# A change to a kernel

A Trainium2 kernel in raw Bass. Each change is traced through the code before it is run; then its result is given, and at the end why.

## The inputs

From the reference program:

~~~python
D_MODEL = 1024
BATCH = 1
SEQ = 1024
DEPTH = 1
BLOCK = 128
FOX_HEADS = 8
FOX_HD = 64
SWA_HEADS = 8
SWA_KV = 2
SWA_HD = 64
WINDOW = 128
POOL_WINDOWS = (2, 4, 8, 16)
POOL_GROUPS = 4
POOL_GW = 128
POOL_W = POOL_GROUPS * POOL_GW
CONV_W = 512
CONV_K = 31
N_BRANCH = 4
PEER_HEADS = 8
PEER_DQ = 256
N_KEYS = 128
N_EXPERTS = N_KEYS * N_KEYS
PEER_TOPK = 16
PEER_CHUNK = 128
LN_EPS = 1e-5
ALPHA = (2 * DEPTH) ** 0.25
BETA = (8 * DEPTH) ** -0.25
IN_SIZES = (FOX_HEADS * FOX_HD, FOX_HEADS * FOX_HD, FOX_HEADS * FOX_HD, FOX_HEADS,
            SWA_HEADS * SWA_HD, SWA_KV * SWA_HD, SWA_KV * SWA_HD,
            POOL_W, 2 * CONV_W, N_BRANCH * D_MODEL)
D_IN = 3 * FOX_HEADS * FOX_HD + FOX_HEADS + SWA_HEADS * SWA_HD + 2 * SWA_KV * SWA_HD + POOL_W + 2 * CONV_W + N_BRANCH * D_MODEL
kernel_name = "fox_pool_conv_swa_peer_deepnorm_hybrid"
_drawn_inputs = setup_inputs
def setup_inputs(seed: int = 0) -> dict:
    key = jax.random.key(seed)
    ks = jax.random.split(key, 32)
    n = lambda k, shape: jax.random.normal(k, shape, jnp.float32)
    L, D = DEPTH, D_MODEL
    return {
        "x": n(ks[0], (BATCH, SEQ, D)),
        "w_in": n(ks[1], (L, D, D_IN)) * D ** -0.5,
        "b_f": 3.0 + 0.5 * n(ks[2], (L, FOX_HEADS)),
        "swa_sinks": 0.5 * n(ks[3], (L, SWA_HEADS)),
        "pool_w": n(ks[4], (L, POOL_GROUPS, POOL_GW, POOL_GW)) * POOL_GW ** -0.5,
        "pool_scale": 1.0 + 0.1 * n(ks[5], (L, POOL_W)),
        "dw_w": n(ks[6], (L, CONV_K, CONV_W)) * CONV_K ** -0.5,
        "dw_b": 0.02 * n(ks[7], (L, CONV_W)),
        "conv_ln_g": 1.0 + 0.1 * n(ks[8], (L, CONV_W)),
        "conv_ln_b": 0.02 * n(ks[9], (L, CONV_W)),
        "p_fox": n(ks[10], (L, FOX_HEADS * FOX_HD, D)) * (FOX_HEADS * FOX_HD) ** -0.5 * BETA,
        "p_swa": n(ks[11], (L, SWA_HEADS * SWA_HD, D)) * (SWA_HEADS * SWA_HD) ** -0.5 * BETA,
        "p_pool": n(ks[12], (L, POOL_W, D)) * POOL_W ** -0.5 * BETA,
        "p_conv": n(ks[13], (L, CONV_W, D)) * CONV_W ** -0.5 * BETA,
        "w_out": n(ks[14], (L, D, D)) * D ** -0.5 * BETA,
        "ln1_g": 1.0 + 0.1 * n(ks[15], (L, D)),
        "ln1_b": 0.02 * n(ks[16], (L, D)),
        "peer_wq": n(ks[17], (L, D, PEER_HEADS * PEER_DQ)) * D ** -0.5,
        "peer_k1": n(ks[18], (L, N_KEYS, PEER_DQ // 2)) * (PEER_DQ // 2) ** -0.5,
        "peer_k2": n(ks[19], (L, N_KEYS, PEER_DQ // 2)) * (PEER_DQ // 2) ** -0.5,
        "peer_u": n(ks[20], (L, N_EXPERTS, D)) * D ** -0.5,
        "peer_v": n(ks[21], (L, N_EXPERTS, D)) * BETA,
        "ln2_g": 1.0 + 0.1 * n(ks[22], (L, D)),
        "ln2_b": 0.02 * n(ks[23], (L, D)),
    }
def setup_inputs(seed=0):
    import zlib
    import numpy as np
    out = dict(_drawn_inputs(seed))
    spreads = {}
    factors = {'swa_sinks': 3.414, 'dw_b': 3.362, 'conv_ln_b': 4.731, 'ln2_b': 2.923}
    for name, (base, spread) in spreads.items():
        noise = np.random.default_rng([zlib.crc32(name.encode()), seed]).standard_normal(out[name].shape)
        drawn = base * np.exp(spread * noise) if base else spread * noise
        out[name] = __import__('jax').numpy.asarray(drawn.astype(out[name].dtype))
    for name, factor in factors.items():
        out[name] = (out[name] * factor).astype(out[name].dtype)
    return out
~~~

## The kernel

This version passes the check below. Parts that the changes do not touch are left out, as marked.

~~~python
from contextlib import ExitStack
from dataclasses import dataclass
import concourse.bass as bass
from concourse import mybir
import numpy as np
ALU = mybir.AluOpType
ACT = mybir.ActivationFunctionType
AX = mybir.AxisListType
F32 = mybir.dt.float32
F16 = mybir.dt.float16
BF16 = mybir.dt.bfloat16
U32 = mybir.dt.uint32
P = 128
D = 1024
T = 1024
KD = D // P
H = 8
HD = 64
CK = 31
NB = 4
TOPK = 16
NKEY = 128
# ... lines 23 to 38 left out
B_ALL = 30
ITEMS = 32
NR = 5
LATE = 4
NROW = 2 * NSEL * NSP - NSEL
NT = 136
@dataclass(frozen=True)
class Group:
    first: bool
    t0: int
    n: int
    nh: int
    @property
    def w(self):
        return self.n // self.nh
    @property
    def c0(self):
        return self.t0 // P
    @property
    def nc(self):
        return self.n // P
    def halves(self):
        return [(h, self.w * h) for h in range(self.nh)]
GA = Group(True, 0, 256, 1)
GB = Group(False, 256, 768, 2)
def spans_of(total, counts):
    out, at = [], total
    for k in counts:
        end = at + k
        if k:
            end = min(end, (at // P + 1) * P)
        out.append((at, end))
# ... lines 71 to 77 stand in the diff
FILL_STEPS = [s for s in range(N_UNIT_B + 2 + 2 * (GB.nc + 1)) if s >= N_UNIT_B or s % 4 != 3]
FILL = 2 * (ITEMS - EARLY)
assert len(FILL_STEPS) == FILL
R_PROJ, R_ATT, R_MERGE = PROJ_ROWS[-1][1], ATT_ROWS[-1][1], MERGE_ROWS[-1][1]
def gelu_points(spans):
    return {i: (b - NSEL) // (2 * NSEL) for i, (a, b) in enumerate(spans) if a < b and b % (2 * NSEL) == NSEL}
def mm3(pe, out, a_hi, a_lo, b_hi, b_lo, first, last):
    pe.matmul(out, a_hi, b_hi, start=first, stop=False)
    pe.matmul(out, a_hi, b_lo, start=False, stop=False)
    return pe.matmul(out, a_lo, b_hi, start=False, stop=last)
def row_at(n):
    c = min(n // (2 * NSEL), HYB)
    return c, n - 2 * NSEL * c + NSEL * (c == HYB)
def row_tile(M, n):
    slot = ROW_SLOT[n]
    return M["ring"][:, slot, :] if slot < NR else M["late_rows"][slot - NR]
def gather_rows(nc, pool, M, A, a, b):
    for n in range(a, min(b, NROW)):
        c, r = row_at(n)
        e = r % NSEL
        if r == 0:
            pool.wait_ge(M["chosen"], c + 1)
        if ROW_AFTER[n] is not None:
            pool.wait_ge(M["used"], ROW_AFTER[n] + 1)
        nc.gpsimd.indirect_dma_start(
            row_tile(M, n), None, A["u" if r < NSEL else "v"],
            bass.IndirectOffsetOnAxis(ap=M["idx"][:, c, e:e + 1], axis=0)).then_inc(M["landed"][ROW_SLOT[n]], 16)
# ... lines 105 to 108 left out
def use_rows(nc, dve, M, a, b):
    hid, gg, acc, used = M["hid"], M["gg"], M["acc"], M["used"]
    for n in range(a, b):
# ... lines 112 to 121 left out
        src = row_tile(M, n)
        dve.wait_ge(M["landed"][ROW_SLOT[n]], 16 * ROW_TURN[n])
        if r < NSEL:
            nc.vector.tensor_tensor_reduce(src, src, x1, 1.0, 0.0, ALU.mult, ALU.add,
                                           hid[:, c % 2, e:e + 1]).then_inc(used, 1)
        elif e < 2:
            nc.vector.tensor_scalar(acc[:, e, :], src, hid[:, c % 2, e:e + 1], None, ALU.mult).then_inc(used, 1)
        else:
            dve.wait_ge(used, n - 1)
            nc.vector.scalar_tensor_tensor(acc[:, e % 2, :], src, hid[:, c % 2, e:e + 1], acc[:, e % 2, :],
                                           ALU.mult, ALU.add).then_inc(used, 1)
        if r == 2 * NSEL - 1:
            dve.drain()
            nc.vector.tensor_tensor(acc[:, 0, :], acc[:, 0, :], acc[:, 1, :], ALU.add)
            dve.drain()
            nc.vector.scalar_tensor_tensor(x1, x1, ALPHA, acc[:, 0, :], ALU.mult, ALU.add)
            dve.drain()
def layer_norm(nc, dve, M, row):
# ... lines 140 to 147 left out
    nc.vector.tensor_scalar(rs[:, 1:2], mv[:, 1:2], EPS, None, ALU.add)
# ... lines 149 to 152 left out
    nc.vector.tensor_scalar(rs[:, 0:1].bitcast(U32), rs[:, 2:3].bitcast(U32), -1.0, ROOT_GUESS, ALU.mult, ALU.add)
    dve.drain()
    for _ in range(3):
        nc.vector.scalar_tensor_tensor(rs[:, 2:3], rs[:, 0:1], rs[:, 1:2], rs[:, 0:1], ALU.mult, ALU.mult)
        dve.drain()
        nc.vector.scalar_tensor_tensor(rs[:, 0:1], rs[:, 2:3], 1.5, rs[:, 0:1], ALU.add, ALU.mult)
        dve.drain()
    return nc.vector.scalar_tensor_tensor(row, row, rs[:, 0:1], shift, ALU.mult, ALU.add)
# ... lines 161 to 166 left out
    assert nums == list(range(nums[0], nums[-1] + 1))
    with nc.Block() as block:
        @block.sync
        def _(sp):
            sp.sem_clear(range(nums[0], nums[-1] + 1))
def project(nc, ctx, M, A, g):
    sem = lambda n: stage_semaphore(nc, M, "project_" + n)
    n, t0, nh = g.n, g.t0, g.nh
    PO, QS, QF, KF, KS, VF, VS = (M[k] for k in "PO QS QF KF KS VF VS".split())
    xh, xl, hc, cacc, wp, pa, pb, rs, fz = (M[k] for k in "xh xl hc cacc wp pa pb rs fz".split())
    ps, cv = M["ps"], M["chan"]
    sq = [pa[:, 0:n], pb[:, 0:n]]
    xf = M["yq"][:, 0:KD * n].rearrange("p (k t) -> p k t", k=KD)
    yT_pool, yT_conv = M["yT_pool"], M["yT_conv"]
    wf = [M["ring"][:, i, :].rearrange("p (k c) -> p k c", k=KD) for i in range(3)]
    NP = len(wp)
    depth = 4 // nh
    dst = ([QF[:, i, :] for i in range(4)] + [KF[:, i, :] for i in range(4)] + [PO[:, i, :] for i in range(4)]
           + [QS[:, i, :] for i in range(4)] + [QF[:, i, :] for i in range(4)] + [KF[:, i, :] for i in range(4)]
           + [KS] + [VF[:, i, :] for i in range(4)] + [VS])
    w_in = [sem(f"w_in{i}") for i in range(3)]
    w_st = [sem(f"w_stored{i}") for i in range(3)]
    x_in = [sem(f"x_in{i}") for i in range(2)]
    c_in = sem("consts_in")
    x_hi, x_lo = sem("x_hi"), sem("x_lo")
# ... lines 192 to 198 stand in the diff
    conv_hi = sem("conv_hi")
    win, pool_mm, pool_hi, pool_lo = sem("windows"), sem("pool_mm"), sem("pool_hi"), sem("pool_lo")
    d_pool = sem("d_pool")
    iota_in = sem("keys_iota_in")
    S = {"exp_in": sem("exp_in"), "exp_out": sem("exp_out"), "sc_free": sem("sc_free"),
         "scores_in": sem("scores_in"), "scores_at": lambda o: 32}
    f_in, f_abs, f_exp, f_ln, f_z = (sem(n) for n in "f_in f_abs f_exp f_ln f_sig".split())
# ... lines 206 to 211 stand in the diff
    def bank(b, half):
        return (b % depth) * nh + half
    def pool_bank(gr):
        return ps[:, 4 + 2 * (gr % 2):4 + 2 * (gr % 2) + nh, 0:g.w]
    @block.sync
    def _(sp):
        for i in range(2):
            sp.dma_start(xf[:, 4 * i:4 * i + 4, :], A["x_t"][:, 4 * i:4 * i + 4, t0:t0 + n]).then_inc(x_in[i], 16)
        if g.first:
            for b in range(3):
                sp.dma_start(wf[b], A["w_t"][b]).then_inc(w_in[b], 16)
        else:
            for b in range(NP):
                sp.dma_start(wp[b][:], A["w_pairs"][b]).then_inc(w_in[b], 16)
        for to, src in M["const_loads"]:
            sp.dma_start(to, src).then_inc(c_in, 16)
        if not g.first:
            for i in range(2):
                sp.dma_start(M["sco"][i], A["scores"][i]).then_inc(S["scores_in"], 16)
            sp.dma_start(M["iota"], A["iota"]).then_inc(iota_in, 16)
        if g.first:
            for b in range(B_ALL):
                sp.wait_ge(w_ready, b + 1)
                if b + 3 < B_ALL:
                    sp.dma_start(wf[b % 3], A["w_t"][b + 3]).then_inc(w_in[b % 3], 16)
# ... lines 237 to 239 left out
        else:
# ... lines 241 to 243 left out
            for b in range(NP, NU):
                sp.wait_ge(unit_done, nh * (b - NP + 1))
                src = A["w_pairs"][b] if b < B_ALL else A["s_pairs"][b - B_ALL][:, :, 0:KD, :]
                sp.dma_start(wp[b % NP][:], src).then_inc(w_in[b % NP], 16)
# ... lines 248 to 253 left out
    def _(act):
# ... lines 255 to 269 left out
        def pool_high(gr):
            act.wait_ge(pool_mm, gr + 1)
            for half, o in g.halves():
                ins = act.activation(yT_pool[:, gr, o // P:(o + g.w) // P, 0, :],
                                     pool_bank(gr)[:, half, :].rearrange("p (b c) -> p b c", c=P),
                                     ACT.Copy, scale=cv[:, 3, gr:gr + 1])
# ... lines 276 to 295 left out
        act.wait_ge(c_in, NCONST)
# ... lines 297 to 299 left out
        for b in range(B_ALL):
            if b == 16:
                act.wait_ge(h_done, 4)
# ... lines 303 to 305 left out
            if b in (5, 11) and not g.first:
                gate_exps(act, M, S, b // 6)
# ... lines 308 to 311 left out
            if b == 7:
                act.wait_ge(evac, 8 * nh)
                for gr in range(4):
                    act.activation(KF[:, gr, :], KF[:, gr, :], ACT.Sigmoid).then_inc(sig, 1)
            if b == 23:
                pool_high(0)
                pool_high(1)
        for b in range(B_ALL, NU):
            evacuate(b)
        pool_high(2)
        pool_high(3)
        for gr in range(4):
            act.wait_ge(centred, gr + 1)
            if gr >= 2:
                act.wait_ge(sq_used, gr - 1)
            act.activation(sq[gr % 2], cacc[:, gr, :], ACT.Square).then_inc(squared, 1)
        act.wait_ge(sq_used, 4)
        for half, o in g.halves():
            ins = act.activation(rs[:, o:o + g.w], ps[:, 6 + half, 0:g.w], ACT.Sqrt, bias=M["eps"][:, 0:1])
        ins.then_inc(std, 1)
        for gr in range(4):
            act.wait_ge(normed, gr + 1)
            act.activation(cacc[:, gr, :], cacc[:, gr, :], ACT.Silu, scale=cv[:, 1, gr:gr + 1],
                           bias=cv[:, 2, gr:gr + 1]).then_inc(silu, 1)
        for gr in range(4):
            act.wait_ge(silu, gr + 1)
            act.activation(yT_conv[:, gr, :, 0, :], cacc[:, gr, :].rearrange("p (a b) -> p a b", b=P),
# ... lines 339 to 344 stand in the diff
        if g.first:
            for b in range(B_ALL):
                s = b % NP
                pool.wait_ge(w_scaled, b + 1)
                nc.gpsimd.tensor_tensor(wp[s][:, 1], wf[b % 3], wp[s][:, 0], ALU.subtract).then_inc(w_ready, 1)
                if b == 4:
# ... lines 351 to 357 stand in the diff
            out = ps[:, bank(b, half), :]
            w_hi, w_lo = wp[b % NP][:, 0], wp[b % NP][:, 1]
            if b < B_T or b >= B_ALL:
                tok = slice(o, o + g.w)
                for k in range(KD):
                    if b == 0 and half == 0:
                        pe.wait_ge(x_lo, k + 1)
                    m = mm3(pe, out[:, 0:g.w], w_hi[:, k, :], w_lo[:, k, :], xh[:, k, tok], xl[:, k, tok],
                            k == 0, k == KD - 1)
            else:
                for q in range(g.w // P):
                    tok = slice(o + P * q, o + P * q + P)
                    for k in range(KD):
                        m = mm3(pe, out[:, P * q:P * q + P], xh[:, k, tok], xl[:, k, tok],
                                w_hi[:, k, :], w_lo[:, k, :], k == 0, k == KD - 1)
            m.then_inc(unit_done, 1)
        def mix_windows(gr):
            pe.wait_ge(win, gr + 1)
            for half, o in g.halves():
                m = pe.matmul(pool_bank(gr)[:, half, :], M["pw"][:, gr, :], PO[:, gr, o:o + g.w], start=True, stop=True)
            m.then_inc(pool_mm, 1)
        def decay_sums():
            pe.wait_ge(f_lo, 1)
            for half, o in g.halves():
                tok = slice(o, o + g.w)
                for k in range(KD):
                    m = mm3(pe, ps[0:H, 4 + half, 0:g.w], M["fwh"][:, k, :], M["fwl"][:, k, :], xh[:, k, tok],
                            xl[:, k, tok], k == 0, k == KD - 1)
            m.then_inc(f_mm, 1)
        for b in range(B_ALL):
            if g.first:
                pe.wait_ge(w_ready, b + 1)
            else:
                pe.wait_ge(w_in[b % NP], 16 * (b // NP + 1))
            for half, o in g.halves():
                if b >= depth:
                    pe.wait_ge(evac, nh * (b - depth) + half + 1)
                unit(b, half, o)
            if b == 22:
                mix_windows(0)
                mix_windows(1)
            if b == 11:
                decay_sums()
        for b in range(B_ALL, NU):
            pe.wait_ge(w_in[b % NP], 16 * (b // NP + 1))
            for half, o in g.halves():
                pe.wait_ge(evac, nh * (b - depth) + half + 1)
                unit(b, half, o)
# ... lines 406 to 412 stand in the diff
                m = pe.matmul(ps[:, 4 + half, 0:g.w], M["mean_w"][:], cacc[:, gr, o:o + g.w], start=gr == 0, stop=gr == 3)
        m.then_inc(mean_mm, 1)
        for gr in range(4):
            pe.wait_ge(squared, gr + 1)
            for half, o in g.halves():
                m = pe.matmul(ps[:, 6 + half, 0:g.w], M["mean_w"][:], sq[gr % 2][:, o:o + g.w], start=gr == 0, stop=gr == 3)
            m.then_inc(sq_used, 1)
    @block.vector
    def _(dve):
        steps = iter(() if g.first else PROJ_ROWS)
        def rows():
            for a, b in [next(steps, (0, 0))]:
                use_rows(nc, dve, M, a, b)
        def decay():
            negc, mid = pa[0:H, 16:16 + n], spare[0:H].bitcast(BF16)[:, 0:n]
            ones, tok = spare[0:H, 0:n], slice(t0, t0 + n)
            dve.wait_ge(f_ln, 1)
            nc.vector.scalar_tensor_tensor(fz, fz, 0.0, fts, ALU.min, ALU.subtract).then_inc(f_z, 1)
            nc.vector.memset(ones, 1.0).then_inc(f_z, 1)
            dve.wait_ge(f_z, 2)
            nc.vector.tensor_tensor_scan(fts, ones, fz, 0.0, ALU.mult, ALU.add).then_inc(f_z, 1)
            dve.wait_ge(f_z, 3)
            if g.first:
                nc.vector.tensor_copy(M["clast"][0:H], fts[:, n - 1:n])
                nc.vector.tensor_scalar(negc, fts, -1.0 / SC, None, ALU.mult)
            else:
                nc.vector.tensor_scalar(negc, fts, M["clast"][0:H], -1.0 / SC, ALU.add, ALU.mult)
# ... lines 440 to 443 left out
            dve.drain()
            nc.vector.tensor_copy(mid, fts)
            dve.drain()
            nc.vector.tensor_copy(c72[32:32 + H, tok], mid)
            nc.vector.tensor_tensor(c72[64:64 + H, tok], fts, mid, ALU.subtract)
            dve.drain()
        nc.vector.memset(M["mean_w"][:], 1.0 / 512)
        if g.first:
            nc.vector.memset(M["eps"][:], EPS)
            nc.vector.memset(hc[:, :, 0:CK - 1], 0.0)
            nc.vector.memset(pa[:, 0:16], 0.0)
            nc.vector.memset(pb[:, 0:16], 0.0)
            nc.vector.memset(M["c72"], 0.0)
        else:
            nc.vector.tensor_copy(hc[:, :, 0:CK - 1], M["halo_conv"])
            nc.vector.memset(pb[:, 0:16], 0.0)
        for k in range(KD):
            dve.wait_ge(x_hi, k + 1)
            nc.vector.tensor_tensor(xl[:, k, :], xf[:, k, :], xh[:, k, :], ALU.subtract).then_inc(x_lo, 1)
        dve.wait_ge(c_in, NCONST)
        if g.first:
            masks = M["masks"]
            nc.vector.tensor_copy(M["ident_b"], masks[:, 384:512])
            nc.vector.tensor_copy(M["fox_mask"], masks[:, 256:384])
            nc.vector.tensor_copy(M["swa_mask"], masks[:, 0:256])
# ... lines 469 to 494 stand in the diff
        taps(0, 8)
        decay()
        dve.wait_ge(evac, nh * 12)
        m = 0
        if g.first:
            nc.vector.tensor_copy(M["halo_pool"], PO[:, :, n - 16:n])
            dve.drain()
        for gr in range(4):
            bufs = [pa, pb]
            if not g.first:
                nc.vector.tensor_copy(pa[:, 0:16], M["halo_pool"][:, gr, :])
            nc.vector.tensor_copy(pa[:, 16:], PO[:, gr, :]).then_inc(d_pool, 1)
            m += 1
            for s in range(gr + 1):
                src, to, k = bufs[s % 2], bufs[(s + 1) % 2], 2 ** s
                dve.wait_ge(d_pool, m)
                nc.vector.tensor_tensor(to[:, k:], src[:, k:], src[:, 0:16 + n - k], ALU.add).then_inc(d_pool, 1)
                m += 1
            R = bufs[(gr + 1) % 2]
            dve.wait_ge(d_pool, m)
            at = 16 if g.first else 0
            if g.first:
                nc.vector.tensor_tensor(M["p16"][:], R[:, 16:32], M["rc"][:, gr, :], ALU.mult).then_inc(d_pool, 1)
                m += 1
            ins = nc.vector.scalar_tensor_tensor(PO[:, gr, at:], R[:, 16 + at:], 0.5 ** (gr + 1), PO[:, gr, at:],
# ... lines 520 to 523 left out
            ins.then_inc(win, 1)
            dve.wait_ge(win, gr + 1)
            if g.first and gr < 3:
                nc.vector.memset(pb[:, 0:16], 0.0)
                nc.vector.memset(pa[:, 0:16], 0.0)
                dve.drain()
        taps(8, 20)
        def pool_low(gr):
            dve.wait_ge(pool_hi, gr + 1)
            for half, o in g.halves():
                q = slice(o // P, (o + g.w) // P)
                ins = nc.vector.scalar_tensor_tensor(
                    yT_pool[:, gr, q, 1, :], pool_bank(gr)[:, half, :].rearrange("p (b c) -> p b c", c=P),
                    cv[:, 3, gr:gr + 1], yT_pool[:, gr, q, 0, :], ALU.mult, ALU.subtract)
            ins.then_inc(pool_lo, 1)
        if g.first:
            pool_low(0)
            pool_low(1)
            taps(20, CK)
        else:
            taps(20, CK)
            pool_low(0)
            pool_low(1)
            for _ in range(3):
                rows()
        pool_low(2)
# ... lines 550 to 556 stand in the diff
                part = cacc[:, gr, o:o + g.w]
                ins = nc.vector.tensor_tensor(part, part, ps[:, 4 + half, 0:g.w], ALU.subtract)
            ins.then_inc(centred, 1)
        for _ in range(4):
            rows()
        dve.wait_ge(std, 1)
        nc.vector.reciprocal(rs[:], rs[:])
        dve.drain()
        for gr in range(4):
            nc.vector.tensor_tensor(cacc[:, gr, :], cacc[:, gr, :], rs[:], ALU.mult).then_inc(normed, 1)
        for _ in range(2):
            rows()
        for gr in range(4):
            dve.wait_ge(conv_hi, gr + 1)
            nc.vector.tensor_tensor(yT_conv[:, gr, :, 1, :], cacc[:, gr, :].rearrange("p (a b) -> p a b", b=P),
                                    yT_conv[:, gr, :, 0, :], ALU.subtract)
        for a, b in steps:
            use_rows(nc, dve, M, a, b)
def attention(nc, ctx, M, A, g):
    sem = lambda n: stage_semaphore(nc, M, "attention_" + n)
    n_tok, t0, c0, ncn = g.n, g.t0, g.c0, g.nc
    ps, ident = M["ps"], M["ident"]
    QF, QS, c72 = M["QF"], M["QS"], M["c72"]
    sb, pt, nb, rsum, zeros = (M[n] for n in "sb pt nb rsum zeros".split())
    yT_fox, yT_swa = M["yT_fox"], M["yT_swa"]
    xh, xl = M["xh"], M["xl"]
# ... lines 583 to 624 left out
        sem(n) for n in "swa_scores swa_max swa_exp swa_den swa_pv swa_y".split())
# ... lines 626 to 681 left out
    def _(pool):
        if not g.first:
            gather_rows(nc, pool, M, A, R_PROJ + NR, R_ATT + NR)
# ... lines 685 to 770 left out
    def _(pe):
        def scores(u):
# ... lines 773 to 778 left out
            qs = QF[lo:lo + HD, j, q * P:q * P + P]
# ... lines 780 to 790 left out
        def turn(k):
# ... lines 792 to 798 left out
            elif kind == "y":
                _, j, q = groups[k]
                m = pe.transpose(bank[:, 0:P], QF[:, j, q * P:q * P + P], ident[:])
# ... lines 802 to 868 left out
        def swa_scores(n):
            N = n + c0
            k0 = P if N == 0 else 0
            for h in range(H):
                r, j = h // 4, h % 4
                lo = r * HD
                at = ps[:, h // 2, 256 * (h % 2):256 * (h % 2) + 256]
                pe.matmul(at[:, k0:], M["slope"][:, h, :], M["swa_mask"][:, k0:], start=True, stop=False)
                for c, w, tile, off in keys_at((N - 1) * P + k0, (N + 1) * P):
                    o = c - (N - 1) * P
                    m = pe.matmul(at[:, o:o + w], QS[lo:lo + HD, j, n * P:n * P + P],
# ... lines 880 to 913 left out
    def _(dve):
        steps = iter(() if g.first else ATT_ROWS)
        def rows():
            for a, b in [next(steps, (0, 0))]:
                use_rows(nc, dve, M, a, b)
# ... lines 919 to 948 left out
        def finish(u):
# ... lines 950 to 955 left out
            nc.vector.tensor_scalar(QF[:, j, c:c + HD], pv_bank(u),
# ... lines 957 to 968 left out
        for u in range(NU + 3):
            if u < NU:
# ... lines 971 to 976 left out
                nc.vector.tensor_tensor_reduce(
                    sb[u % 3][:, 0:W], ps[:, b0:b0 + 2, :].rearrange("p a b -> p (a b)")[:, 0:W],
                    zeros[:, 0:W], -SC, 3e38, ALU.add, ALU.min, nb[:, u % 4:u % 4 + 1]).then_inc(s_read, 1)
# ... lines 980 to 988 left out
            rows()
# ... lines 990 to 1012 left out
        for n in range(ncn + 1):
            if n < ncn:
# ... lines 1015 to 1017 left out
                nc.vector.tensor_tensor(M["wden"][:], M["wrs"][:], M["es"][:], ALU.add)
# ... lines 1019 to 1029 left out
            rows()
        for a, b in steps:
            use_rows(nc, dve, M, a, b)
def merge(nc, ctx, M, A, g):
    sem = lambda n: stage_semaphore(nc, M, "merge_" + n)
# ... lines 1035 to 1096 left out
    def _(pool):
        if not g.first:
            gather_rows(nc, pool, M, A, R_ATT + NR, R_MERGE + NR)
# ... lines 1100 to 1174 left out
    def _(dve):
        steps = iter(() if g.first else MERGE_ROWS)
        def rows(half=None):
            a, b = now
            mid = a + (b - a) // 2
            use_rows(nc, dve, M, *((a, b) if half is None else ((a, mid), (mid, b))[half]))
# ... lines 1181 to 1191 left out
        for i in range(ITEMS):
# ... lines 1193 to 1202 left out
            rows(0)
            if b:
# ... lines 1205 to 1207 left out
                ins = nc.vector.tensor_tensor(mT[m % 2], mT[m % 2], tmp, ALU.add)
# ... lines 1209 to 1214 left out
            rows(1)
        merged_low(KD - 1)
        dve.wait_ge(ln_in, 16)
        for c in range(g.nc):
# ... lines 1219 to 1222 left out
            rows(0)
            dve.drain()
            dve.wait_ge(mix, c + 1)
            nc.vector.scalar_tensor_tensor(x1, ps[:, 4 * (c % 2):4 * (c % 2) + 2, :].rearrange("p a b -> p (a b)"),
                                           RWS, xin[c % 2], ALU.mult, ALU.add).then_inc(summed, 1)
            dve.drain()
            layer_norm(nc, dve, M, x1)
            rows(1)
# ... lines 1231 to 1237 left out
def score_row(pe, M, i, s_out, s_mm, quarters=False):
# ... lines 1239 to 1250 left out
def choose(nc, dve, M, S, sco, c, o, k0, k1):
    cand, v16, ix, top, pos, posf, gx, gsum, iota = (M[n] for n in "cand v16 ix top pos posf gx gsum iota".split())
    idx, gg, pick = M["idx"], M["gg"], M["pick"]
    sc = sco.rearrange("p (b n) -> p b n", n=NKEY)
    oh = sco.rearrange("p (e a) -> p e a", a=16)
# ... lines 1256 to 1259 left out
    for k in range(k0, k1):
        if k < 16:
            if k == 0:
                dve.wait_ge(S["scores_in"], S["scores_at"](o))
# ... lines 1264 to 1280 left out
        elif k < 83:
            v = v16[:].rearrange("p (h s) a -> p h s a", s=2)
            va, vb = v[:, :, 0, :], v[:, :, 1, :]
            if k == 80:
                nc.vector.tensor_tensor(cand[:, :, 0:16], vb, va[:, :, 0:1].to_broadcast([P, H, 16]), ALU.add)
            elif k == 81:
                for h in range(H):
                    nc.vector.tensor_tensor(
                        cand[:, h, 16:72].rearrange("p (a b) -> p a b", b=8),
                        v16[:, 2 * h, 1:8].rearrange("p (a o) -> p a o", o=1).to_broadcast([P, 7, 8]),
                        v16[:, 2 * h + 1:2 * h + 2, 0:8].to_broadcast([P, 7, 8]), ALU.add)
            else:
                nc.vector.tensor_tensor(cand[:, :, 72:80], va[:, :, 8:16], vb[:, :, 0:1].to_broadcast([P, H, 8]),
                                        ALU.add)
# ... lines 1295 to 1315 left out
        elif k == 123:
            nc.vector.tensor_tensor(gx[:].rearrange("p (h k) -> p h k", h=H), top[:],
                                    top[:, :, 0:1].to_broadcast([P, H, TOPK]), ALU.subtract).then_inc(S["exp_in"], 1)
# ... lines 1319 to 1326 left out
        elif k == 125:
# ... lines 1328 to 1330 left out
            nc.vector.tensor_scalar(posf[:, 0, :], posf[:, 0, :], -1.0, 0.0, ALU.add, ALU.max)
            nc.vector.tensor_tensor(posf[:, 1, :], posf[:, 1, :], posf[:, 2, :], ALU.subtract)
            dve.drain()
        elif k == 126:
            nc.vector.tensor_tensor(posf[:, 0, :], posf[:, 0, :], posf[:, 2, :], ALU.add)
            nc.vector.tensor_tensor(posf[:, 1, :], posf[:, 1, :], posf[:, 3, :], ALU.add)
# ... lines 1337 to 1349 left out
        elif k in (129, 132):
            s = (k - 129) // 3
            ins = nc.vector.tensor_reduce(keys_of[:, s, :], oh, AX.X, ALU.add)
            if s:
                ins.then_inc(S["sc_free"], 1)
            dve.drain()
        elif k == 133:
            ka, kb = keys_of[:, 0, :], keys_of[:, 1, :]
            if c == HYB:
                nc.vector.scalar_tensor_tensor(posf[:, 0, :], ka, float(NKEY), kb, ALU.mult, ALU.add)
                dve.drain()
                nc.vector.tensor_copy(idx[:, c, :], posf[:, 0, :])
                nc.vector.tensor_scalar(M["place"], posf[:, 0, :], float(P), M["lane"], ALU.mult, ALU.add)
            elif c < NSP:
                nc.vector.scalar_tensor_tensor(idx[:, c, :], ka, float(NKEY), kb, ALU.mult, ALU.add)
            else:
                if c - NSP >= 2:
                    dve.wait_ge(S["tri_mm"], c - NSP - 1)
                nc.vector.tensor_copy(pick[:, (c - NSP) % 2, 0:2, :], keys_of)
            dve.wait_ge(S["exp_out"], o + 1)
            nc.vector.tensor_reduce(gsum[:], gx[:].rearrange("p (h k) -> p h k", h=H), AX.X, ALU.add)
# ... lines 1371 to 1374 left out
        elif k == 135:
            to = gg[:, c, :] if c < NSP else pick[:, (c - NSP) % 2, 2, :]
            nc.vector.tensor_tensor(to.rearrange("p (h k) -> p h k", h=H), gx[:].rearrange("p (h k) -> p h k", h=H),
                                    gsum[:].rearrange("p (h o) -> p h o", o=1).to_broadcast([P, H, TOPK]),
                                    ALU.mult).then_inc(M["chosen"] if c < NSP else S["picked"], 1)
            dve.drain()
def gate_exps(act, M, S, o):
    act.wait_ge(S["exp_in"], o + 1)
    act.activation(M["gx"][:], M["gx"][:], ACT.Exp).then_inc(S["exp_out"], 1)
def ffn_head(nc, ctx, M, A):
    sem = lambda n: stage_semaphore(nc, M, "head_" + n)
    ps, hp, sco = M["ps"], M["hp"], M["sco"]
# ... lines 1387 to 1391 left out
    def _(sp):
        for i in range(NA):
            sp.wait_ge(s_out, 4 * i + 4)
            sp.dma_start(A["scores"][i], sco[i]).then_inc(kept, 16)
        sp.wait_ge(kept, 16 * NA)
    @block.tensor
    def _(pe):
        turn_row(pe, M, 0, 0, turned)
        for i in range(NA):
            pe.wait_ge(t_lo, i + 1)
            if i + 1 < NA:
                turn_row(pe, M, i + 1, i + 1, turned)
            score_row(pe, M, i, s_out, s_mm)
    @block.scalar
    def _(act):
        for i in range(NA):
            act.wait_ge(turned, i + 1)
            act.activation(hp[i % 2][0], ps[:, 0:2, :].rearrange("p a b -> p (a b)"), ACT.Copy).then_inc(t_hi, 1)
        for i in range(NA):
            for q in range(4):
                act.wait_ge(s_mm, 4 * i + q + 1)
                act.activation(sco[i][:, 512 * q:512 * q + 512], ps[:, 6 + q % 2, :], ACT.Copy, scale=RWS
                               ).then_inc(s_out, 1)
    @block.vector
    def _(dve):
        for i in range(NA):
            dve.wait_ge(t_hi, i + 1)
            nc.vector.tensor_tensor(hp[i % 2][1], ps[:, 0:2, :].rearrange("p a b -> p (a b)"), hp[i % 2][0],
                                    ALU.subtract).then_inc(t_lo, 1)
XROWS = list(range(GB.c0, T // P))
# ... lines 1422 to 1431 stand in the diff
def block_at(row):
    return next(u for u in range(2 * NBLK) if dense_row(u) >= row)
CHOICE_AT = {}
for _c, (_u, _v) in CHOICE_SPAN.items():
    _a, _b = dense_row(_u), dense_row(_v)
    for _n in range(_a, _b):
        CHOICE_AT.setdefault(_n, []).append((_c, NT * (_n - _a) // (_b - _a), NT * (_n - _a + 1) // (_b - _a)))
ONEHOT_AT = {}
for _w, _u in enumerate(WINDOW_AT):
    for _q in range(32):
        ONEHOT_AT.setdefault(dense_row(_u - 1 + _q / 2), []).append((_w, _q))
PRODUCT_AT = {}
# ... lines 1444 to 1450 stand in the diff
for _n in range(LATE_FROM, NROW):
    _m = (_n - LATE_FROM) % (NR + LATE)
    ROW_SLOT.append(NR + _m if _m < LATE else (LATE_FROM + _m - LATE) % NR)
    ROW_AFTER.append(next((k for k in range(_n - 1, -1, -1) if ROW_SLOT[k] == ROW_SLOT[_n]), None))
ROW_TURN = [ROW_SLOT[:n + 1].count(ROW_SLOT[n]) for n in range(NROW)]
VALUES_FROM = dense_row(CHOICE_SPAN[HYB][1]) + NR + 3
def ffn(nc, ctx, M, A, out):
    sem = lambda n: ctx.enter_context(nc.semaphore(n))
    ps, ident = M["ps"], M["ident"]
    big, hp, sco, ln = M["big"], M["hp"], M["sco"][0], M["ln"]
    stage, hout, ohs, x1t, ut = (M[n] for n in "stage hout ohs x1t ut".split())
    mp = M["mp"]
    wst = big[:].rearrange("p (i t) -> p i t", t=P)
    pr = [big[:, 1536 * i:1536 * i + 1536].rearrange("p (d j t) -> p d j t", d=ND, j=4) for i in range(3)]
    ht = [big[:, 4608 + 1536 * i:4608 + 1536 * i + 1536].rearrange("p (j d t) -> p j d t", j=4, d=ND) for i in range(3)]
    vt = [big[:, 9216 + 1024 * i:9216 + 1024 * i + 1024] for i in range(6)]
    o2, ah, o1 = (ohs[:, 1024 * i:1024 * i + 1024].bitcast(F16).rearrange("p (s t n) -> p s t n", s=4, t=4)
                  for i in range(3))
    uk = [u.rearrange("p (k e) -> p k e", k=KD) for u in ut]
    again = ut
    side = M["side"]
    iota, pick, pt, gh16 = M["iota"], M["pick"], M["pick_t"], M["gh16"]
    x1 = M["x1"]
    turned, t_hi, t_lo, s_mm, s_out, s_stored, x1_stored = (
        sem(n) for n in "turned t_hi t_lo s_mm s_out s_stored x1_stored".split())
# ... lines 1476 to 1489 left out
        sem(n) for n in "sparse_done dense_done again_in stored sparse_stored".split())
    S = {"exp_in": exp_in, "exp_out": exp_out, "sc_free": sc_free, "scores_in": sc_in,
# ... lines 1492 to 1495 left out
    def _(sp):
# ... lines 1497 to 1502 left out
        def choice_load(k):
            if k:
                sp.wait_ge(sc_free, k)
            sp.dma_start(sco, A["scores"][CHOICES[k]]).then_inc(sc_in, 16)
# ... lines 1507 to 1553 left out
    def _(pool):
# ... lines 1555 to 1566 left out
        for n in range(R_MERGE + NR, NROW):
# ... lines 1568 to 1571 left out
            gather_rows(nc, pool, M, A, n, n + 1)
# ... lines 1573 to 1581 left out
    def _(pe):
# ... lines 1583 to 1614 left out
        for u in range(NBLK):
            for w, at in enumerate(WINDOW_AT):
                if u == at - 1:
                    turn_picks(w)
                if at <= u < at + 16:
                    for q in range(2 * (u - at), 2 * (u - at) + 2):
# ... lines 1621 to 1633 left out
    def _(act):
# ... lines 1635 to 1654 left out
        gate_exps(act, M, S, 0)
# ... lines 1656 to 1684 left out
        for u in range(NBLK):
            for w, at in enumerate(WINDOW_AT):
                if u == at - 1:
# ... lines 1688 to 1690 left out
                if at <= u < at + 16:
                    for q in range(2 * (u - at), 2 * (u - at) + 2):
                        weights_out(w, q)
                    for q in range(2 * (u - at) + 2, min(2 * (u - at) + 4, 32)):
# ... lines 1695 to 1712 left out
            for c, at in EXP_BLOCK.items():
                if at == u:
                    gate_exps(act, M, S, CHOICES.index(c))
            for c, at in GELU_BLOCK.items():
                if at == u:
                    gate_hidden(act, M, c)
        gate_exps(act, M, S, CHOICES.index(4))
        gate_hidden(act, M, 3)
    @block.vector
    def _(dve):
# ... lines 1723 to 1726 left out
        def pick_chunk(c, a, b):
            choose(nc, dve, M, S, sco, c, CHOICES.index(c), a, b)
# ... lines 1729 to 1771 left out
        for d in range(ND):
# ... lines 1773 to 1775 left out
            nc.vector.scalar_tensor_tensor(again[d], again[d], ALPHA,
                                           ps[:, 2 + 2 * d:4 + 2 * d, :].rearrange("p a b -> p (a b)"), ALU.mult, ALU.add)
# ... lines 1778 to 1781 left out
def group_views(M, g, names):
    for i, name in enumerate(("PO", "QS", "QF")):
        M[name] = M["yq"][:, 4 * g.n * i:4 * g.n * (i + 1)].rearrange("p (j t) -> p j t", j=4)
    M["yT_pool"], M["yT_swa"], M["yT_fox"] = (pair_view(M[k]) for k in ("PO", "QS", "QF"))
    M["KF"], M["VF"], M["KS"], M["VS"] = names
def conv_consts(nc, ctx, M, A, first):
# ... lines 1788 to 1790 left out
    M["dw"] = s("dw_sb", [P, 4, CK], F32)
# ... lines 1792 to 1798 left out
    loads = [(M["chan"][:], A["chan"]), (M["dw"][:], A["dw"]), (M["pw"][:], A["pool_w"]),
# ... lines 1800 to 1806 left out
def mixer(nc, M, A, g, late=None):
    tag = "a" if g.first else "b"
    n = g.n
    if g.first:
        M["KF_all"], M["VF_all"], M["KS_all"], M["VS_all"] = ((M["kva"][i], None) for i in range(4))
        group_views(M, g, M["kva"])
    else:
        big = M["big"]
        kvb = big[:, 0:10 * n]
        b = [kvb[:, 0:4 * n].rearrange("p (j t) -> p j t", j=4), kvb[:, 4 * n:8 * n].rearrange("p (j t) -> p j t", j=4),
             kvb[:, 8 * n:9 * n], kvb[:, 9 * n:10 * n]]
        a = M["kva"]
        M["KF_all"], M["VF_all"], M["KS_all"], M["VS_all"] = ((a[i], b[i]) for i in range(4))
        group_views(M, g, b)
    with ExitStack() as c1:
        s1 = lambda k, s, d: c1.enter_context(nc.sbuf_tensor(k + tag, s, d))
        if g.first:
            M["cacc"] = s1("conv_acc_", [P, 4, n], F32)[:]
            M["wp"] = [s1(f"w_pair_{i}", [P, 2, KD, P], F16)[:] for i in range(3)]
            M["pa"], M["pb"] = s1("window_a_", [P, 16 + n], F32)[:], s1("window_b_", [P, 16 + n], F32)[:]
        else:
            M["cacc"] = big[:, 8192:8192 + 4 * n].rearrange("p (g t) -> p g t", g=4)
            at = 8192 + 4 * n
            M["wp"] = [pair_tile(big, at + 1024 * i, KD) for i in range(3)]
            at += 3072
            M["pa"], M["pb"] = (big[:, at + (16 + n) * i:at + (16 + n) * (i + 1)] for i in range(2))
            M["sco"] = [big[:, 4 * n:4 * n + 2 * H * NKEY], big[:, 8192:8192 + 2 * H * NKEY]]
            choice_views(M, big, 4 * n + 2 * H * NKEY)
        M["rs"] = M["acc"][:, 0, 0:n]
        M["fz"] = M["acc"][0:H, 1, 0:n]
        M["spare"] = s1("spare_", [P, n], F32)[:]
        conv_consts(nc, c1, M, A, g.first)
        project(nc, c1, M, A, g)
    if late is not None:
        late()
    with ExitStack() as c2:
        s2 = lambda k, s, d: c2.enter_context(nc.sbuf_tensor(k + tag, s, d))
        if g.first:
            zeros, probs = s2("zeros_", [P, g.t0 + n], F32)[:], s2("probs_sb_", [P, 3, T], F32)[:]
            turned = s2("probs_t_", [P, 16, P], F32)[:]
            M["kt"] = s2("keys_t_", [P, 2, NKEY], F32)
        else:
            zeros, probs = big[:, 8192:9216], big[:, 9216:12288].rearrange("p (a t) -> p a t", a=3)
            turned = big[:, 12288:14336].rearrange("p (b t) -> p b t", t=P)
            M["kt"] = None
            M["gpair"] = [pair_tile(big, 14336 + 1024 * i, KD) for i in range(2)]
            M["graw"] = [s2(f"gate_sums_{i}", [P, n], F32)[:] for i in range(2)]
        M["zeros"] = zeros
        M["sb"] = [probs[:, i, :] for i in range(3)]
        M["pt"] = [turned[:, 0:8, :], turned[:, 8:16, :]]
        M["sp"] = probs[:, 0:2, :].rearrange("p a (h k) -> p (a h) k", h=4)
        M["spt"] = turned
        M["nb"], M["rsum"] = s2("nb_", [P, 4], F32), s2("rsum_", [P, 4], F32)
        for k in "wmx wnb snb es wrs wden".split():
            M[k] = s2(k + "_", [P, H], F32)
        attention(nc, c2, M, A, g)
    with ExitStack() as c3:
        s3 = lambda k, s, d: c3.enter_context(nc.sbuf_tensor(k + tag, s, d))
        if g.first:
# ... lines 1866 to 1887 left out
def pair_tile(big, at, k):
    return big[:, at:at + P * k].bitcast(F16).rearrange("p (a k c) -> p a k c", a=2, c=P)
def folded_view(big):
    return big[:].bitcast(F16).rearrange("p (q a k n) -> p q a k n", q=4, a=2, k=KD)
def group_inputs(nc, ctx, M, g):
    tag = "a" if g.first else "b"
    sb = lambda k, s, d: ctx.enter_context(nc.sbuf_tensor(k + tag, s, d))
    raw = sb("conv_in_", [P, 4 * (g.n + CK - 1)], F32)
    M["hc_raw"] = raw
    M["hc"] = raw[:].rearrange("p (g t) -> p g t", g=4)
    M["yT_conv"] = pair_view(raw[:, 0:4 * g.n].rearrange("p (j t) -> p j t", j=4))
    M["xh"], M["xl"] = sb("x_hi_t_", [P, KD, g.n], F16), sb("x_lo_t_", [P, KD, g.n], F16)
def choice_views(M, big, at):
    for n, shape in (("iota", (NKEY,)), ("cand", (H, 80)), ("v16", (2 * H, 16)), ("ix", (2 * H, 16)), ("top", (H, 16)),
                     ("pos", (H, 16)), ("posf", (4, NSEL)), ("gx", (NSEL,)), ("gsum", (H,))):
        size = int(np.prod(shape))
        view = big[:, at:at + size]
        if n in ("ix", "pos"):
            view = view.bitcast(U32)
        M[n] = view if len(shape) == 1 else view.rearrange("p (a b) -> p a b", a=shape[0])
        at += size
# ... lines 1909 to 1918 left out
        M[n] = ctx.enter_context(nc.sbuf_tensor(name + tag, shape, dt))
def build_mix(nc, ctx, A, out):
    keep = lambda n, s, d: ctx.enter_context(nc.sbuf_tensor(n, s, d))
    sem = lambda n: ctx.enter_context(nc.semaphore(n))
    M = {}
    M["ps"] = ctx.enter_context(nc.psum_tensor("ps", [P, 8, 512], F32))
    M["ident"] = keep("ident", [P, P], F32)
    M["eps"] = keep("eps", [P, 1], F32)
    M["ring"] = keep("rows", [P, NR, D], F32)
    x1a = keep("x1_first", [P, GA.nc, D], F32)
    M["acc"] = keep("row_sums", [P, 2, D], F32)
# ... lines 1930 to 1935 left out
    M["landed"] = [sem(f"landed{i}") for i in range(NR + LATE)]
# ... lines 1937 to 1954 left out
    A = dict(A)
# ... lines 1956 to 1960 left out
        A[n] = nc.dram_tensor(n + "_kept", shape, dt, kind="Internal").ap()
    A["h_side_blocks"] = A["h_side"].rearrange("(b j e t) o -> b e j (t o)", j=2, e=P, t=P)
    A["v_blocks"] = A["v"].rearrange("(b e) c -> b e c", e=P)
    with ExitStack() as early:
        group_inputs(nc, early, M, GA)
        M["wo"] = ([yq[:, 12 * na + 1024 * k:12 * na + 1024 * k + 1024].bitcast(F16).rearrange("p (a c) -> p a c", a=2)
                    for k in range(6)]
                   + [M["acc"][:, k, :].bitcast(F16).rearrange("p (a c) -> p a c", a=2) for k in range(2)])
# ... lines 1969 to 1971 left out
        with ExitStack() as head:
            hp = head.enter_context(nc.sbuf_tensor("row_t_pairs_a", [P, 2, 2, D], F16))
            M["hp"] = [[hp[:, a, b, :] for b in range(2)] for a in range(2)]
            sco = head.enter_context(nc.sbuf_tensor("scores_in_a", [P, 2 * H * NKEY], F32))
            M["sco"] = [sco[:], yq[:, 12 * na:12 * na + 2 * H * NKEY]]
            ffn_head(nc, head, M, A)
    clear_stages(nc, M)
    with ExitStack() as late:
# ... lines 1980 to 1993 left out
        M["sco"] = [sb("scores_in", [P, 2 * H * NKEY], F32)[:]]
# ... lines 1995 to 2003 left out
def layout(x, w_in, b_f, swa_sinks, pool_w, pool_scale, dw_w, dw_b, conv_ln_g, conv_ln_b,
# ... lines 2005 to 2010 left out
    at = dict(zip(names, zip(np.cumsum([0] + sizes[:-1]), sizes)))
    cols = {n: w[:, a:a + s] for n, (a, s) in at.items()}
# ... lines 2013 to 2019 left out
    def rows(v):
        return np.broadcast_to(np.asarray(v)[0][None, :], (P, np.asarray(v).shape[1]))
# ... lines 2022 to 2041 left out
    out = {
# ... lines 2043 to 2047 left out
        "b_f": np.asarray(b_f)[0][:, None], "sinks": rows(swa_sinks),
        "pool_w": np.asarray(pool_w)[0].transpose(1, 0, 2),
        "chan": np.stack([chans(dw_b), chans(conv_ln_g), chans(conv_ln_b), chans(pool_scale)], 1),
        "dw": np.asarray(dw_w)[0].reshape(CK, 4, P).transpose(2, 1, 0),
        "ln": np.stack([rows(ln1_g), rows(ln1_b), rows(ln2_g), rows(ln2_b)], 1),
# ... lines 2053 to 2064 left out
    A = {n: nc.dram_tensor(n, a.shape, mybir.dt.from_np(a.dtype), kind="ExternalInput").ap()
         for n, a in arrays.items()}
# ... lines 2067 to 2071 left out
~~~

## The check

Each version is built for the chip and then run in the instruction-level simulator with its race detector on. The run must end, and the outputs must be finite and agree with the reference within bounds. A version can fail by a data race, a semaphore race, a deadlock, NaN or inf, wrong values, a read of memory that it has not written, or a refusal by the build. The simulator fills memory that was never written with NaN and refuses most reads of bytes that still belong to an earlier tile.

## Change 1, to the kernel above

~~~diff
--- before.py
+++ after.py
@@ -71,7 +71,7 @@
         at = end
     return out
 N_UNIT_B = 4 * GB.nc * 2
-PROJ_ROWS = spans_of(0, [1] * 35)
+PROJ_ROWS = spans_of(0, [2] * 6 + [2, 3] * 7 + [2] + [2] * 3 + [2] * 6 + [1] * 4 + [1] * 2)
 ATT_ROWS = spans_of(PROJ_ROWS[-1][1], [0] + [4] * (N_UNIT_B + 2) + [9] * (GB.nc + 1))
 MERGE_ROWS = spans_of(ATT_ROWS[-1][1], [2] * ITEMS + [5] * GB.nc)
 EARLY = 6
@@ -192,7 +192,7 @@
     w_scaled, w_ready = sem("w_scaled"), sem("w_ready")
     unit_done, evac = sem("unit_done"), sem("evac")
     sig, h_done = sem("conv_sigmoid"), sem("conv_gated")
-    tap = sem("conv_tap")
+    tap, pool_tap = sem("conv_tap"), sem("conv_tap_pool")
     f_split, f_lo, f_mm = sem("f_split"), sem("f_lo"), sem("f_mm")
     mean_mm, centred, squared, sq_used, std, normed, silu = (
         sem(k) for k in "mean_mm centred squared sq_used conv_std normed silu".split())
@@ -206,6 +206,7 @@
     early_st = sem("early_gates_stored")
     fts, spare, c72 = M["acc"][0:H, 0, 0:n], M["spare"], M["c72"]
     NEARLY = 0 if g.first else EARLY
+    dve_taps = range(4) if g.first else range(2)
     NU = B_ALL + NEARLY
     block = ctx.enter_context(nc.Block())
     NCONST = 16 * len(M["const_loads"])
@@ -339,6 +340,14 @@
                            ACT.Copy).then_inc(conv_hi, 1)
     @block.gpsimd
     def _(pool):
+        def pool_taps(k):
+            for gr in (2, 3):
+                acc, src, w = cacc[:, gr, :], hc[:, gr, k:k + n], M["dw"][:, gr, k:k + 1]
+                if k == 0:
+                    nc.gpsimd.tensor_scalar(acc, src, w, cv[:, 0, gr:gr + 1], ALU.mult, ALU.add).then_inc(pool_tap, 1)
+                else:
+                    pool.wait_ge(pool_tap, 2 * k + gr - 3)
+                    nc.gpsimd.scalar_tensor_tensor(acc, src, w, acc, ALU.mult, ALU.add).then_inc(pool_tap, 1)
         def decay_low():
             pool.wait_ge(f_split, 1)
             nc.gpsimd.tensor_tensor(M["fwl"][:], M["fwf"][:], M["fwh"][:], ALU.subtract).then_inc(f_lo, 1)
@@ -351,7 +360,15 @@
                     decay_low()
         else:
             decay_low()
-            gather_rows(nc, pool, M, A, 0, R_PROJ + NR)
+            gather_rows(nc, pool, M, A, 0, NR)
+            pool.wait_ge(c_in, NCONST)
+            pool.wait_ge(h_done, 4)
+            at = NR
+            for k in range(CK):
+                pool_taps(k)
+                if k >= 10:
+                    gather_rows(nc, pool, M, A, at, at + 4 if k + 1 < CK else R_PROJ + NR)
+                    at += 4
     @block.tensor
     def _(pe):
         def unit(b, half, o):
@@ -406,7 +423,9 @@
         for gr in (2, 3):
             pe.wait_ge(pool_lo, gr - 1)
             mix_windows(gr)
-        pe.wait_ge(tap, 4 * CK)
+        pe.wait_ge(tap, len(dve_taps) * CK)
+        if not g.first:
+            pe.wait_ge(pool_tap, 2 * CK)
         pe.wait_ge(pool_lo, 4)
         for half, o in g.halves():
             for gr in range(4):
@@ -469,26 +488,30 @@
             nc.vector.tensor_copy(M["sel_b"], M["sel"][:])
             for h in range(H):
                 nc.vector.tensor_scalar(M["slope"][:, h, :], masks[:, 384:512], masks[:, 512 + h:513 + h], None, ALU.mult)
-        if not g.first:
+        def conv_inputs():
+            for gr in range(4):
+                dve.wait_ge(sig, gr + 1)
+                nc.vector.tensor_tensor(hc[:, gr, CK - 1:], QF[:, gr, :], KF[:, gr, :], ALU.mult).then_inc(h_done, 1)
+            dve.wait_ge(h_done, 4)
+        if g.first:
+            conv_inputs()
+        else:
             dve.wait_ge(iota_in, 16)
-            for i in range(2):
-                choose(nc, dve, M, S, M["sco"][i], i, i, 0, NT)
-        for _ in range(6):
-            rows()
-        for gr in range(4):
-            dve.wait_ge(sig, gr + 1)
-            nc.vector.tensor_tensor(hc[:, gr, CK - 1:], QF[:, gr, :], KF[:, gr, :], ALU.mult).then_inc(h_done, 1)
-        dve.wait_ge(h_done, 4)
+            choose(nc, dve, M, S, M["sco"][0], 0, 0, 0, NT)
+            conv_inputs()
+            choose(nc, dve, M, S, M["sco"][1], 1, 1, 0, NT)
+            for _ in range(6):
+                rows()
         if g.first:
             nc.vector.tensor_copy(M["halo_conv"], hc[:, :, n:n + CK - 1])
         def taps(a, b):
             for k in range(a, b):
-                for gr in range(4):
+                for gr in dve_taps:
                     acc, src, w = cacc[:, gr, :], hc[:, gr, k:k + n], M["dw"][:, gr, k:k + 1]
                     if k == 0:
                         nc.vector.tensor_scalar(acc, src, w, cv[:, 0, gr:gr + 1], ALU.mult, ALU.add).then_inc(tap, 1)
                     else:
-                        dve.wait_ge(tap, 4 * k + gr - 3)
+                        dve.wait_ge(tap, len(dve_taps) * (k - 1) + gr + 1)
                         nc.vector.scalar_tensor_tensor(acc, src, w, acc, ALU.mult, ALU.add).then_inc(tap, 1)
                 if k % 2:
                     rows()
@@ -550,7 +573,9 @@
         pool_low(3)
         for _ in range(6):
             rows()
-        dve.wait_ge(tap, 4 * CK)
+        dve.wait_ge(tap, len(dve_taps) * CK)
+        if not g.first:
+            dve.wait_ge(pool_tap, 2 * CK)
         dve.wait_ge(mean_mm, 1)
         for gr in range(4):
             for half, o in g.halves():
@@ -1422,10 +1447,10 @@
 CHOICES = [2, 5, 6, 7, 3, 4]
 SCORE_ROWS = spans_of(R_MERGE, [14, 14, 7, 7, 7, 7])
 R_SCORE = SCORE_ROWS[-1][1]
-WINDOW_AT = [30, 58, 86]
+WINDOW_AT = [30, 58, 96]
 ROWS_U_BLOCK = 2.9
-ROWS_V_BLOCK = 2.1
-CHOICE_SPAN = {5: (0, 20), 6: (24, 47), 7: (52, 75), 3: (82, 105), 4: (112, 150)}
+ROWS_V_BLOCK = 2.2
+CHOICE_SPAN = {5: (0, 20), 6: (24, 47), 7: (52, 75), 3: (78, 92), 4: (112, 141)}
 NORM_AT = {520: 0, 528: 1}
 def dense_row(u):
     return int(R_SCORE + 4 + ROWS_U_BLOCK * min(u, NBLK) + ROWS_V_BLOCK * max(u - NBLK, 0))
@@ -1444,7 +1469,7 @@
 for _j in range(NBLK // 4):
     PRODUCT_AT.setdefault(min(dense_row(NBLK - 2 + 4 * _j), NROW - 1), []).append(_j)
 GELU_BLOCK = {2: block_at(5 * NSEL) - 1}
-EXP_BLOCK = {5: 21, 6: 48, 7: 76, 3: 106}
+EXP_BLOCK = {5: 21, 6: 48, 7: 76, 3: 93}
 LATE_FROM = dense_row(NBLK + 3)
 ROW_SLOT = [n % NR for n in range(LATE_FROM)]
 ROW_AFTER = [n - NR if n >= NR else None for n in range(LATE_FROM)]
~~~

### Trace

1. Hunks in order.
 - `PROJ_ROWS`: 36 entries instead of 35, larger row counts; moves `R_PROJ`, `ATT_ROWS`, `MERGE_ROWS`.
 - New semaphore `pool_tap`; new `dve_taps` (4 groups in stage A, 2 in stage B).
 - Pool: new `pool_taps(k)` writes `cacc[:, 2:4, :]` from `hc`, with row gathers interleaved from k = 10.
 - PE: the wait before the mean matmuls becomes `len(dve_taps) * CK` plus `pool_tap` 2*CK.
 - DVE: order becomes `choose` 0, `conv_inputs`, `choose` 1, then six `rows()`; taps cover only `dve_taps`.
 - DVE: the wait before centring gains `pool_tap`.
 - Constants for the final stage: `WINDOW_AT`, `ROWS_V_BLOCK`, `CHOICE_SPAN`, `EXP_BLOCK`.

2. Row budget. The entries sum to 12 + 7*5 + 2 + 6 + 12 + 4 + 2 = 73, and none reaches a clip at 128. The `rows()` calls are 6 early, 15 in the taps (odd k from 1 to 29), 3, 6, 4 and 2, which is 36. So `R_PROJ` is 73, and `R_PROJ + NR` is 78.

3. `pool_taps` counts. At k = 0, two increments give 2. At k = 1, gr 2 waits for 2*1+2-3 = 1 and gr 3 waits for 2. At k = 15 the waits are 29 and 30, and at k = 30 they are 59 and 60; the end is 62 = 2*CK. Each wait names the same group's previous tap. The one producer is Pool, whose tap instructions are waited on by count. The DVE form with two groups waits for 2*(k-1)+gr+1, so k = 1 gives 1 and 2, and the end is 62. With four groups it gives 4k+gr-3 as before. The counts are sound.

4. Operands of the Pool taps. `cacc` and `hc` lie in SBUF, as do `M["dw"]` and `cv`, all F32. Pool has no PSUM operand here. The Trainium skill does not say whether a Pool `scalar_tensor_tensor` is refused; no printed line refuses it either. The constants are covered by `pool.wait_ge(c_in, NCONST)`. The input `hc[:, gr, CK-1:]` is covered by `h_done` 4. The halo part of `hc` is copied by DVE before `conv_inputs` on the same queue, with many instructions and waits in between.

5. What else occupies the bytes of `cacc` in stage B? With n = 768, `cacc` is `big[:, 8192:8192 + 4 * n]`, columns 8192 to 11264. Group 0 is 8192..8960, group 1 is 8960..9728, group 2 is 9728..10496, group 3 is 10496..11264. `M["sco"][1]` is `big[:, 8192:8192 + 2 * H * NKEY]`, columns 8192..10240. Group 2 therefore shares columns 9728..10240 with the second score tile, which is the last four of its sixteen 128-column blocks.

6. Is the first Pool tap ordered after `choose(..., M["sco"][1], 1, 1, 0, NT)`? Pool's path is `decay_low()`, then `gather_rows(nc, pool, M, A, 0, NR)`. Row 0 has c = 0 and r = 0, so it waits for `chosen` 1, given by `choose` 0 at k = 135. Rows 0..4 have no `ROW_AFTER`. Then come `c_in` and `h_done` 4, and then the k = 0 `tensor_scalar` into `cacc[:, 2, :]`.

7. DVE's path is `choose` 0, `conv_inputs()` (increments `h_done` to 4), then `choose` 1. All four increments of `h_done` precede `choose` 1, and `chosen` 1 does too. Nothing Pool has waited for comes from `choose` 1. So Pool overwrites 9728..10240 while DVE reads the scores there through `sc` and later writes and reduces one-hots there through `oh`. In the old order, the taps that wrote `cacc` followed both choices on DVE's own queue. This is an unordered write against reads and writes, and the timing overlaps too: `choose` 1 is 136 steps long and starts just when `h_done` reaches 4, while Pool needs only a few DMA issues before its tap.

8. Do ACT's evacuations have the same trouble, since `h_done` 4 at b = 16 no longer implies both choices? The scratch of `choice_views` starts at 5120 and takes 2184 columns, to 7304, so it overlaps VF (3072..6144), KS (6144..6912) and VS (6912..7680). `dst` reaches KS at b = 24 and VF from 25. PE's `mix_windows(0)` after unit 22 waits for `win` 1, which DVE gives after `choose` 1 in its queue. ACT's `pool_high(0)` at b = 23 depends on that. Units 16..23 write QF and KF, below 3072 or outside `big`. That hazard is closed by `pe.wait_ge(win, gr + 1)`.

9. ACT against the moved choice: b = 5 waits for `exp_in` 1 from `choose` 0, b = 7 gives `sig`, and b = 11 waits for `exp_in` 2 from `choose` 1. DVE needs `sig` between them, and b = 7 lies between 5 and 11. No cycle arises there.

10. Gathers between taps: at trip k, rows 5+4(k-10) to four beyond are issued. k = 10 gives 5..8, k = 20 gives 45..48, k = 26 gives 69..72. Row 72 waits for `used` 72-5+1 = 68. How far can DVE go before it needs Pool's last tap? Before `dve.wait_ge(pool_tap, 2 * CK)` it has made 30 `rows()` calls: 12+35+2+6+12 = 67 rows. `use_rows` gives one `used` per row, so `used` stops at 67.

11. Pool stands at row 72 for `used` 68, having issued taps to k = 26, so `pool_tap` is at most 54. DVE stands for 62. Neither moves: a deadlock on every schedule. Past it, `at` would be 85 at k = 30 against an end of 78, so that range would be empty and `attention` would gather rows 78..84 a second time.

12. The final-stage constants: `EXP_BLOCK` 3 at 93 follows the span end 92, and `WINDOW_AT` 96 follows. The details rest on lines left out; they come much later than either fault.

13. Ranking. Two faults follow from printed lines. The race on columns 9728..10240 happens at Pool's first tap, early in stage B's projection. The deadlock comes at tap 27, after `choose` 1 and dozens of rows. Both are certain, and the race is met first under the race detector. The forecast is a data race, with a hang as the next likeliest report.

Verdict before the run: it fails with a data race (chance of passing: 2 in 100).

### Result

The version was refused by the build.

~~~text
ValueError: I-5569: Engine Pool is invalid for TensorScalarPtr instruction. Must be DVE. A scalar_tensor_tensor runs only on the Vector engine (DVE), and the compiler refuses the program. Use nc.vector.scalar_tensor_tensor
  line 1864, in mixer: project(nc, c1, M, A, g)
  line 341, in project: @block.gpsimd
  line 368, in _: pool_taps(k)
  line 350, in pool_taps: nc.gpsimd.scalar_tensor_tensor(acc, src, w, acc, ALU.mult, ALU.add).then_inc(pool_tap, 1)
~~~

## Trying a fix

The message refuses `nc.gpsimd.scalar_tensor_tensor` in `pool_taps(k)`, the change's new branch for k above 0: that operation runs only on DVE. The traceback points past the k = 0 `tensor_scalar`, so that form was accepted. To keep these taps on Pool, the repair here multiplies with `tensor_scalar`, then adds with `tensor_tensor`, and needs space for the product. Columns 768 to 1023 of both planes of `M["acc"]` lie outside `rs`, `fz` and `fts`, and rows below 73 do not use `acc`; a view of 2 x 192 columns holds one half of 384. The count becomes 2 + 30 * 8 = 242, so both final waits change. Hidden behind the refusal are the race of step 7, cured by waiting for `chosen` 2, and the deadlock of step 11, cured by gathering rows from 72 after the last tap.

~~~diff
--- before.py
+++ after.py
@@ -347,6 +347,13 @@
                     nc.gpsimd.tensor_scalar(acc, src, w, cv[:, 0, gr:gr + 1], ALU.mult, ALU.add).then_inc(pool_tap, 1)
                 else:
-                    pool.wait_ge(pool_tap, 2 * k + gr - 3)
-                    nc.gpsimd.scalar_tensor_tensor(acc, src, w, acc, ALU.mult, ALU.add).then_inc(pool_tap, 1)
+                    prod = M["acc"][:, :, n:n + g.w // 2]
+                    for half, o in g.halves():
+                        done = 8 * k + 4 * gr + 2 * half - 14
+                        part = cacc[:, gr, o:o + g.w].rearrange("p (a b) -> p a b", a=2)
+                        piece = hc[:, gr, k + o:k + o + g.w].rearrange("p (a b) -> p a b", a=2)
+                        pool.wait_ge(pool_tap, done)
+                        nc.gpsimd.tensor_scalar(prod, piece, w, None, ALU.mult).then_inc(pool_tap, 1)
+                        pool.wait_ge(pool_tap, done + 1)
+                        nc.gpsimd.tensor_tensor(part, part, prod, ALU.add).then_inc(pool_tap, 1)
         def decay_low():
             pool.wait_ge(f_split, 1)
@@ -364,10 +371,13 @@
             pool.wait_ge(c_in, NCONST)
             pool.wait_ge(h_done, 4)
+            pool.wait_ge(M["chosen"], 2)
             at = NR
             for k in range(CK):
                 pool_taps(k)
                 if k >= 10:
-                    gather_rows(nc, pool, M, A, at, at + 4 if k + 1 < CK else R_PROJ + NR)
-                    at += 4
+                    to = min(at + 4, PROJ_ROWS[29][1] + NR)
+                    gather_rows(nc, pool, M, A, at, to)
+                    at = to
+            gather_rows(nc, pool, M, A, at, R_PROJ + NR)
     @block.tensor
     def _(pe):
@@ -426,5 +436,5 @@
         pe.wait_ge(tap, len(dve_taps) * CK)
         if not g.first:
-            pe.wait_ge(pool_tap, 2 * CK)
+            pe.wait_ge(pool_tap, 8 * CK - 6)
         pe.wait_ge(pool_lo, 4)
         for half, o in g.halves():
@@ -576,5 +586,5 @@
         dve.wait_ge(tap, len(dve_taps) * CK)
         if not g.first:
-            dve.wait_ge(pool_tap, 2 * CK)
+            dve.wait_ge(pool_tap, 8 * CK - 6)
         dve.wait_ge(mean_mm, 1)
         for gr in range(4):
~~~

Pool now issues only a form that it was already allowed and a `tensor_tensor`, as it does elsewhere. Each product and sum waits for the one before. Row 71 needs `used` 67, which DVE reaches before it waits for the taps; rows 72 to 77 follow them. The risks are left-out users of the spare columns of `acc`, and the final-stage constants with their moved row positions, which no run has yet tested. Chance of passing: 72 in 100.

The patched version passed the check.

The run confirms the patched version as a whole under the check; it was not run on a chip. The patch cures the refusal and keeps the groups 2 and 3 taps on Pool. The `chosen` wait and the later rows were not tested alone. The `chosen` wait gives up Pool's overlap with the second choice, even for group 3, which lies clear of its scores; a wait only before group 2's first tap would order the overlap, but it would free group 3 only if group 3's taps were issued ahead of it, since `pool_taps` starts with group 2. That the spare columns of `acc` are free at that point is partly a guess: `M["wo"]` also views both of its planes in full, and the lines that load and read it are left out, as are some of `use_rows`.

## Why change 1 failed

The rule comes from the message and holds while the program is being built, so no semaphore value or memory access matters: the engine has to accept the operation itself. Before the change all four groups' taps went through `nc.vector` on DVE's queue, where this form is accepted. A Pool `tensor_scalar` with a `[P, 1]` scalar stays in the patched version, so what is refused is `scalar_tensor_tensor`, not every Pool instruction with such a scalar.

On a chip. The build refuses this version, so no program exists and nothing reaches a chip.

The trace in hindsight. Step 4 went wrong. It asked whether Pool may run `scalar_tensor_tensor` and moved on with "no printed line refuses it either", so the absence of a rule served as a pass. In the printed kernel before the change every `scalar_tensor_tensor` goes through `nc.vector`, while Pool's printed arithmetic is only `tensor_tensor`; the opcode was new on that engine and deserved weight. Step 13 then ranked two runtime faults first, though a refusal precedes any run.

The counts of steps 10 and 11 and the overlap of step 5 hold on a recount, but the failing version reached neither fault. The patched version closes both paths, and no run showed either fault by itself.

To carry over. When a change moves work to `nc.gpsimd`, check each opcode against what Pool is known to accept before tracing order. A `scalar_tensor_tensor` there is refused, while `tensor_scalar` followed by `tensor_tensor` built here.
